# A change to a kernel

A Trainium2 kernel in raw Bass. Each change is traced through the code before it is run; then its result is given, and at the end why.

## The inputs

From the reference program:

~~~python
D_MODEL = 1024
BATCH = 1
SEQ = 512
DEPTH = 4
N_MIXERS = 3
N_NSA = (DEPTH + 2) // 3
N_SGU = (DEPTH + 1) // 3
N_POOL = DEPTH // 3
RMS_EPS = 1e-6
LN_EPS = 1e-5
NEG_INF = -1e30
FORCE_SCORE = 1e9
NSA_HEADS = 16
NSA_KV_GROUPS = 4
NSA_HPG = NSA_HEADS // NSA_KV_GROUPS
NSA_HEAD_DIM = D_MODEL // NSA_HEADS
CMP_BLOCK = 32
CMP_STRIDE = 16
CMP_HIDDEN = 4 * NSA_HEAD_DIM
SEL_BLOCK = 64
SEL_TOPN = 16
WINDOW = 512
NSA_QBLOCK = 64
NSA_IN = NSA_HEADS * NSA_HEAD_DIM + 6 * NSA_KV_GROUPS * NSA_HEAD_DIM + 3 * NSA_HEADS
ROPE_THETA = 500000.0
ROPE_DIM = NSA_HEAD_DIM // 4
SGU_GROUPS = 8
SGU_WIDTH = D_MODEL
SGU_GROUP_DIM = SGU_WIDTH // SGU_GROUPS
SGU_CHUNK = 128
POOL_WINDOWS = (2, 4, 8, 16)
POOL_GROUPS = len(POOL_WINDOWS)
POOL_WIDTH = D_MODEL
POOL_GROUP_DIM = POOL_WIDTH // POOL_GROUPS
FFN_HIDDEN = -(-8 * D_MODEL // (3 * 256)) * 256
kernel_name = 'hybrid_nsa_gmlp_pool_swiglu_trunk'
~~~

The reference program's inputs, by name, type and shape:

~~~text
x: float32 [1, 512, 1024]
positions: int32 [1, 512]
mix_norm: float32 [4, 1024]
ffn_norm: float32 [4, 1024]
final_norm: float32 [1024]
nsa_w_in: float32 [2, 1024, 2608]
nsa_cmp_pos_k: float32 [2, 32, 64]
nsa_cmp_k_w1: float32 [2, 2048, 256]
nsa_cmp_k_w2: float32 [2, 256, 64]
nsa_cmp_pos_v: float32 [2, 32, 64]
nsa_cmp_v_w1: float32 [2, 2048, 256]
nsa_cmp_v_w2: float32 [2, 256, 64]
nsa_w_out: float32 [2, 1024, 1024]
sgu_w_in: float32 [1, 1024, 2048]
sgu_ln_g: float32 [1, 1024]
sgu_ln_b: float32 [1, 1024]
sgu_w_s: float32 [1, 8, 128, 128]
sgu_b_s: float32 [1, 8, 128]
sgu_w_out: float32 [1, 1024, 1024]
pool_w_in: float32 [1, 1024, 1024]
pool_w_grp: float32 [1, 4, 256, 256]
pool_scale: float32 [1, 1024]
pool_w_out: float32 [1, 1024, 1024]
ffn_w_gate_up: float32 [4, 1024, 5632]
ffn_w_down: float32 [4, 2816, 1024]
~~~

## The kernel

This version passes the check below. Parts that the changes do not touch are left out, as marked.

~~~python
from contextlib import ExitStack
import numpy as np
import concourse.bass as bass
from concourse import mybir
F32 = mybir.dt.float32
F32R = mybir.dt.float32r
BF16 = mybir.dt.bfloat16
I32 = mybir.dt.int32
ALU = mybir.AluOpType
ACT = mybir.ActivationFunctionType
AX = mybir.AxisListType
P = 128
S = 512
D = 1024
MT = D // P
TT = S // P
HEADS, GROUPS, DH = 16, 4, 64
NCMP = 32
# ... lines 19 to 21 left out
RING = 4
# ... lines 23 to 29 stand in the diff
MIXERS = (("nsa", 0), ("sgu", 0), ("pool", 0), ("nsa", 1))
MIX_BLOCKS = {"nsa": 38, "sgu": 25, "pool": 18}
FFN_BLOCKS = 2 * HIDDEN_TILES + MT * len(PARTS)
(KC, VC, KS, KWIN, W1K, W1V, W2, Q, GATE, V, NSA_OUT) = (0, 2, 4, 6, 8, 12, 16, 17, 25, 26, 30)
# ... lines 34 to 39 left out
PAR = {}
_at = 0
for _name, _n in (("gn", 9 * MT), ("ln_g", MT), ("ln_b", MT), ("pool_scale", MT), ("pos", 2 * 2 * 16),
                  ("invf", 1), ("anyvalid", 1), ("corr", 4 * POOL_PAD)):
# ... lines 44 to 51 stand in the diff
        self.mix, self.ffn, self.nsa = [], [], []
# ... lines 53 to 66 left out
    def part_block(self, l, p):
        up = self.ffn[l] + sum(2 * n + MT for n in PARTS[:p])
# ... lines 69 to 74 stand in the diff
    with ctx:
        def sb(name, shape, dt):
            return ctx.enter_context(nc.sbuf_tensor(name, shape, dt))
# ... lines 78 to 84 stand in the diff
        w_lo = sb("w_lo", [P, RING, BW], F32R)
        hid_hi = sb("hid_hi", [P, MT, S], F32R)
        hid_lo = sb("hid_lo", [P, MT, S], F32R)
        mix_hi = sb("mix_hi", [P, MT, S], F32R)
        mix_lo = sb("mix_lo", [P, MT, S], F32R)
        big = sb("big", [P, 2 * GROUPS * KCW], F32)
        tmp = sb("tmp", [P, 4, S], F32)
        rstat = sb("rstat", [P, S + 2 * TT], F32)
        vstat = sb("vstat", [P, S + 2 * TT], F32)
        work = sb("work", [P, 2, S], F32)
        work2 = sb("work2", [P, 2, S], F32)
        rope = sb("rope", [P, 2, S], F32)
        sm_hi = sb("sm_hi", [P, GROUPS, 4 * DH], F32R)
        sm_lo = sb("sm_lo", [P, GROUPS, 4 * DH], F32R)
        par = sb("par", [P, PAR_COLS], F32)
        ident = sb("ident", [P, P], F32)
        tril = sb("tril", [P, P], BF16)
        ones = sb("ones", [P, P], F32R)
# ... lines 103 to 109 stand in the diff
        vc_hi = sb("vc_hi", [P, DH], F32R)
# ... lines 111 to 128 stand in the diff
        cm_lo = mix_lo[:, :, :].rearrange("p (v k) t -> p v (k t)", v=2)
        kc2 = big[:, :].rearrange("p (v g t) -> p v g t", v=2, g=GROUPS)
        qf = big[:, 0:MT * S].rearrange("p (m t) -> p m t", m=MT)
# ... lines 132 to 139 left out
        bias_t = work[:, :, :].rearrange("p a b -> p (a b)")
        bs_t = work2[:, :, :].rearrange("p a b -> p (a b)")
# ... lines 142 to 147 stand in the diff
        def tile(t, m):
            return t[:, m, :] if type(m) is int else t[:, bass.ds(m, 1), :].rearrange("p o t -> p (o t)")
        def g_of(n, m):
            return par[:, bass.ds(PAR["gn"] + n * MT + m, 1)]
# ... lines 152 to 159 left out
        taken = sem("taken")
        xs_hi_ready, xs_lo_ready = sem("xs_hi_ready"), sem("xs_lo_ready")
# ... lines 162 to 167 left out
        con_ready, ones_ready, rope_step, rope_sin = (sem(n) for n in (
            "con_ready", "ones_ready", "rope_step", "rope_sin"))
        tab_ready = sem("tab_ready")
        rq_hi_ready, rq_lo_ready, swapped, rot_b, rotated = (sem(n) for n in (
            "rq_hi_ready", "rq_lo_ready", "swapped", "rot_b", "rotated"))
        kc_rows, key_hi_ready, key_lo_ready = sem("kc_rows"), sem("key_hi_ready"), sem("key_lo_ready")
        kc_pad = sem("kc_pad")
# ... lines 175 to 189 stand in the diff
            sem(n) for n in ("ws_masked", "bias_ready", "u_gelu", "mixed", "sv_ready", "mix_full",
                             "mix_hi_ready", "mix_lo_ready"))
        pool_step, d_full, d_hi, d_lo, y_hi, y_lo, z_pad = (sem(n) for n in (
            "pool_step", "d_full", "d_hi", "d_lo", "y_hi", "y_lo", "z_pad"))
        y_out = sem("y_out")
        norm_of_mixer = lambda l: 2 * l
        norm_of_ffn = lambda l: 2 * l + 1
        def wait_past(eng, sem_, value):
            if not (type(value) is int and value <= 0):
                eng.wait_ge(sem_, value)
# ... lines 200 to 224 left out
        def _(gp):
            def squares(n):
# ... lines 227 to 230 left out
                gp.tensor_tensor(work[:, 0, :], x[:, 0, :], x[:, 0, :], ALU.mult).then_inc(sq_step, 1)
                with gp.Fori(1, MT) as m:
                    wait_x(gp, n, m)
                    gp.wait_ge(sq_step, 2 * m + base - 1)
                    gp.tensor_tensor(work2[:, 0, :], tile(x, m), tile(x, m), ALU.mult).then_inc(sq_step, 1)
# ... lines 236 to 256 stand in the diff
                    group(g)
# ... lines 258 to 266 left out
        def _(act):
            def split(b, slot=None):
# ... lines 269 to 271 left out
                act.wait_ge(raw_full[k], 16 * (nth + 1) if nth is not None else (b - k) * 8 + 16)
                if not (type(b) is int and b < RING):
                    act.wait_ge(block_done, b - RING + 1)
                nc.scalar.activation(w_hi[:, slot, :], raw[:, k, :], ACT.Copy).then_inc(w_hi_ready, 1)
            def split_after(b, slot):
# ... lines 277 to 283 stand in the diff
            def root(n):
                act.wait_ge(var_ready, 2 * (n + 1))
                nc.scalar.activation(rstat[:, :], vstat[:, :], ACT.Sqrt).then_inc(std_ready, 1)
# ... lines 287 to 334 left out
            def nsa(l, a):
# ... lines 336 to 405 left out
                for t in range(TT):
# ... lines 407 to 469 stand in the diff
                    group(g)
# ... lines 471 to 521 left out
            nc.scalar.activation(tril[:, :], con[:, CON["tril"]:CON["tril"] + P], ACT.Copy).then_inc(con_ready, 1)
            nc.scalar.activation(swap[:, :], con[:, CON["swap"]:CON["swap"] + P], ACT.Copy).then_inc(con_ready, 1)
            nc.scalar.activation(ident_b[:, :], con[:, CON["ident"]:CON["ident"] + P], ACT.Copy
                                 ).then_inc(con_ready, 1)
            nc.scalar.activation(causal_b[:, :], con[:, CON["causal"]:CON["causal"] + P], ACT.Copy
# ... lines 527 to 533 stand in the diff
            for b in range(AHEAD):
                split(b)
            act.wait_ge(rope_step, ROPE_STEPS)
            nc.scalar.activation(rope[:, 1, :], tmp[:, 1, :], ACT.Sin).then_inc(rope_sin, 1)
            nc.scalar.activation(rope[:, 0, :], tmp[:, 2, :], ACT.Sin).then_inc(rope_sin, 1)
# ... lines 539 to 551 left out
        def _(dve):
# ... lines 553 to 558 left out
                split(b + AHEAD, (slot + AHEAD) % RING)
# ... lines 560 to 566 stand in the diff
                nc.vector.tensor_tensor(sq_lo, work[:, 0, :], f32(sq_hi), ALU.subtract).then_inc(sq_lo_ready, 1)
            def rsqrt_steps(v, y, t, sem_, base):
                nc.vector.reciprocal(y, y).then_inc(sem_, 1)
                dve.wait_ge(sem_, base + 1)
                nc.vector.tensor_tensor(t, y, y, ALU.mult).then_inc(sem_, 1)
# ... lines 572 to 646 left out
            def nsa(l, a):
# ... lines 648 to 759 left out
                split_after(b, slot)
# ... lines 761 to 860 stand in the diff
                for half in range(2):
# ... lines 862 to 993 left out
            angle_step(10, nc.vector.tensor_scalar(turn, ang, float(np.pi / 2), None, ALU.add))
            angle_step(11, nc.vector.tensor_scalar(aux, turn, float(np.pi), -2.0 * float(np.pi), ALU.is_gt,
# ... lines 996 to 1002 stand in the diff
                if kind == "nsa":
# ... lines 1004 to 1017 left out
        def _(pe):
            def mm(out_, w, v, start, stop):
                return nc.tensor.matmul(out_, w, v, start=start, stop=stop)
            def mm3(out_, w, v, start, stop):
                mm(out_, w[0], v[0], start, False)
                mm(out_, w[0], v[1], False, False)
                return mm(out_, w[1], v[0], False, stop)
            def wslot(slot, at, n=P):
                return w_hi[:, slot, at:at + n], w_lo[:, slot, at:at + n]
            def open_block(b):
                pe.wait_ge(w_lo_ready, b + 1)
                if not (type(b) is int and b < RING):
                    pe.wait_ge(taken, b - RING + 1)
            def project(b, slot, nk, mov, ready=None):
                open_block(b)
                for k in range(nk):
                    if ready is not None:
# ... lines 1035 to 1041 stand in the diff
                pe.wait_ge(sq_lo_ready, n + 1)
                if n == 0:
# ... lines 1044 to 1046 left out
                for t in range(TT):
                    mm(bank[5][:, 2 * t:2 * t + 2], sq_hi[:, bass.ts(t, P)], ones[:, 0:2], True, False)
                    last = mm(bank[5][:, 2 * t:2 * t + 2], sq_lo[:, bass.ts(t, P)], ones[:, 0:2], False, True)
# ... lines 1050 to 1083 left out
            def values(b0, banks, free, width=S):
                pe.wait_ge(taken, free)
                for j in range(4):
                    pe.wait_ge(w_lo_ready, b0 + j + 1)
# ... lines 1088 to 1094 stand in the diff
                B = plan.mix[l]
# ... lines 1096 to 1130 left out
                b, slot = B + GATE, (B + GATE) % RING
# ... lines 1132 to 1138 stand in the diff
                attention(l, a)
# ... lines 1140 to 1162 stand in the diff
                            mm(dst[:, bass.ts(j, NCMP)], q, kc_hi[:, bass.ds(g * NCMP, NCMP)], False, False)
                            last = mm(dst[:, bass.ts(j, NCMP)], q, kc_lo[:, bass.ds(g * NCMP, NCMP)], False, j == 3)
                    else:
                        br, j = (r - 1) // 4, (r - 1) % 4
                        q = q_st[:, j, bass.ts(t, P)]
                        width = P * (t + 1)
# ... lines 1169 to 1171 left out
                        mm(dst[:, 0:width], q, keys[1], False, False)
# ... lines 1173 to 1229 stand in the diff
                for k in range(MT):
# ... lines 1231 to 1255 left out
            def pool(l):
# ... lines 1257 to 1262 left out
                for i in range(2):
# ... lines 1264 to 1268 left out
                    for q in range(4):
# ... lines 1270 to 1274 left out
                        for c in range(2):
                            k = 2 * (2 * i + q // 2) + c
                            pe.wait_ge(d_lo, k + 1)
                            last = mm3(bank[q][:, :], wslot(slot, (2 * q + c) * P), hid(k), c == 0, c == 1)
                    last.then_inc(block_done, 1)
# ... lines 1280 to 1286 stand in the diff
                    nsa(l, a)
# ... lines 1288 to 1332 left out
        both = np.stack([gate, lin], axis=1)
# ... lines 1334 to 1343 left out
    def put(name, v, at=0):
# ... lines 1345 to 1358 left out
    half = ROPE_DIM // 2
# ... lines 1360 to 1367 left out
def _consts():
    con = np.zeros((P, CON_COLS), np.float32)
    r = np.arange(P)
    con[:, CON["ident"]:CON["ident"] + P] = np.eye(P)
    half = ROPE_DIM // 2
# ... lines 1373 to 1378 left out
    n = np.arange(P) % NCMP
# ... lines 1380 to 1386 stand in the diff
    from concourse.bass_utils import run_bass_kernel_spmd
    i = {k: np.asarray(v) for k, v in inputs.items()}
    plan = Plan(mixers)
# ... lines 1390 to 1405 left out
~~~

## The check

Each version is built for the chip and then run in the instruction-level simulator with its race detector on. The run must end, and the outputs must be finite and agree with the reference within bounds. A version can fail by a data race, a semaphore race, a deadlock, NaN or inf, wrong values, a read of memory that it has not written, or a refusal by the build. The simulator fills memory that was never written with NaN and refuses most reads of bytes that still belong to an earlier tile.

## Change 1, to the kernel above

~~~diff
--- before.py
+++ after.py
@@ -23,7 +23,6 @@
 RAW = 2
 AHEAD = RING - 1
 KCW = S + 16
-VW = DH + 2
 POOL_PAD = 16
 RMS_EPS, LN_EPS, NEG = 1e-6, 1e-5, -1e30
 ROPE_THETA, ROPE_DIM = 500000.0, 16
@@ -44,8 +43,8 @@
     PAR[_name] = _at
     _at += _n
 PAR_COLS = _at
-CON = {"ident": 0, "swap": 128, "causal": 256, "tril": 384, "cmask": 512, "blk": 512 + TT * P}
-CON_COLS = CON["blk"] + 4
+CON = {"ident": 0, "swap": 128, "causal": 256, "tril": 384, "cmask": 512, "end": 512 + TT * P}
+CON_COLS = CON["end"]
 class Plan:
     def __init__(self, mixers):
         self.mixers = mixers
@@ -69,6 +68,18 @@
         return up, up + 2 * PARTS[p]
     def norm_blocks(self, n):
         return self.out_block(n // 2) if n % 2 else self.part_block(n // 2 - 1, 2)[1]
+UNITS, PACKS = 9 * TT, 5 * TT
+def pack_end(s):
+    if not 0 <= s < UNITS:
+        return None
+    t, r = s // 9, s % 9
+    return 5 * t + r // 2 if r % 2 == 0 else None
+def pack_splits(c):
+    w = P if c % 5 == 0 else 2 * P * (c // 5 + 1)
+    return [(i, min(S, w - S * i)) for i in range(-(-w // S))]
+def splits_before(c):
+    return sum(len(pack_splits(i)) for i in range(c))
+SPLITS = splits_before(PACKS)
 def build(nc, x_in, positions, stream, params, consts, b_s, out, mixers=MIXERS):
     plan = Plan(mixers)
     ctx = ExitStack()
@@ -78,7 +89,7 @@
         def sem(name):
             return ctx.enter_context(nc.semaphore(name))
         x = sb("x", [P, MT, S], F32)
-        xs_hi = sb("xs_hi", [P, MT * S + 64], F32R)
+        xs_hi = sb("xs_hi", [P, MT, S], F32R)
         xs_lo = sb("xs_lo", [P, MT, S], F32R)
         raw = sb("raw", [P, RAW, BW], F32)
         w_hi = sb("w_hi", [P, RING, BW], F32R)
@@ -103,7 +114,6 @@
         swap = sb("swap", [P, P], F32R)
         ident_b = sb("ident_b", [P, P], BF16)
         causal_b = sb("causal_b", [P, P], BF16)
-        blk = sb("blk", [P, 4], F32R)
         cmask_b = sb("cmask_b", [P, TT, P], BF16)
         kc_hi = sb("kc_hi", [P, P], F32R)
         kc_lo = sb("kc_lo", [P, P], F32R)
@@ -111,18 +121,26 @@
         vc_lo = sb("vc_lo", [P, DH], F32R)
         gates = sb("gates", [P, TT, 3, HEADS], F32)
         nmax = sb("nmax", [P, 4, 4], F32)
-        den = sb("den", [P, 3, 4], F32)
-        wgt = sb("wgt", [P, 3, 4], F32)
+        den = sb("den", [P, 4], F32)
+        cden = sb("cden", [P, 2, 4], F32)
         bnst = sb("bnst", [P, TT, 2, 6], F32)
         mv = sb("mv", [P, TT, 2], F32)
         lstd = sb("lstd", [P, 4, TT], F32)
         bank = [ctx.enter_context(nc.psum_tensor(f"bank{i}", [P, S], F32)) for i in range(8)]
-        xh = xs_hi[:, 0:MT * S].rearrange("p (m t) -> p m t", m=MT)
-        val_hi = xs_hi[:, 0:TT * 8 * VW].rearrange("p (t n c) -> p t n c", t=TT, n=8)
-        val_lo = xs_hi[:, TT * 8 * VW:TT * 8 * (VW + DH)].rearrange("p (t n c) -> p t n c", t=TT, n=8)
-        q_st = xs_lo[:, 0:4, :]
-        pt_hi = xs_lo[:, 4:6, :]
-        pt_lo = xs_lo[:, 6:8, :]
+        q_st = xs_hi[:, 0:4, :]
+        q_by_half = q_st.rearrange("p (jj h) t -> p h jj t", h=2)
+        vs_hi = xs_hi[:, 4:6, :].rearrange("p a (k c) -> p (a k) c", k=2).rearrange(
+            "p t (b h d) -> p t b h d", b=2, h=2)
+        vs_lo = xs_hi[:, 6:8, :].rearrange("p a (k c) -> p (a k) c", k=2).rearrange(
+            "p t (b h d) -> p t b h d", b=2, h=2)
+        pt_hi = xs_lo[:, 0:4, :]
+        pt_lo = xs_lo[:, 4:8, :]
+        val = tmp
+        prob = [w[:, k, :] for w in (work, work2) for k in range(2)]
+        vcr_hi = sm_hi[:, 2:3, :].rearrange("p o (g d) -> p (o g) d", g=GROUPS)
+        vcr_lo = sm_lo[:, 2:3, :].rearrange("p o (g d) -> p (o g) d", g=GROUPS)
+        vcs_hi = sm_hi[:, 0:2, :].rearrange("p a (k h d) -> p (a k) h d", k=2, h=2)
+        vcs_lo = sm_lo[:, 0:2, :].rearrange("p a (k h d) -> p (a k) h d", k=2, h=2)
         key_hi = hid_hi[:, :, :].rearrange("p (r g) t -> p r g t", r=2)
         key_lo = hid_lo[:, :, :].rearrange("p (r g) t -> p r g t", r=2)
         cm_hi = mix_hi[:, :, :].rearrange("p (v k) t -> p v (k t)", v=2)
@@ -142,6 +160,7 @@
         v_hi = hid_hi[:, :, :].rearrange("p m t -> p (m t)").rearrange("p (t c) -> p t c", t=TT)
         v_lo = hid_lo[:, :, :].rearrange("p m t -> p (m t)").rearrange("p (t c) -> p t c", t=TT)
         con = big[:, 0:CON_COLS]
+        diag = vstat[:, 0:4 * P].rearrange("p (k n) -> p k n", k=4)
         rrow, rcol = rstat[:, 0:S], rstat[:, S:S + 2 * TT].rearrange("p (t c) -> p t c", c=2)
         def f32(ap):
             return ap.bitcast(F32)
@@ -175,15 +194,16 @@
         cm_full, cm_hi_ready, cm_lo_ready = sem("cm_full"), sem("cm_hi_ready"), sem("cm_lo_ready")
         ch_full, ch_hi_ready = sem("ch_full"), sem("ch_hi_ready")
         kcmp_hi, vcmp_full, vcmp_hi, vcmp_lo = (sem(n) for n in ("kcmp_hi", "vcmp_full", "vcmp_hi", "vcmp_lo"))
-        vcb_zero, vcb_hi, vcb_lo, val_ones, val_hi_ready = (sem(n) for n in (
-            "vcb_zero", "vcb_hi", "vcb_lo", "val_ones", "val_hi_ready"))
+        vcr_ready, vcs_zero = sem("vcr_ready"), sem("vcs_zero")
         gate_ready = sem("gate_ready")
         q_hi_ready, q_lo_ready = sem("q_hi_ready"), sem("q_lo_ready")
-        score_ready, max_ready, prob_ready, prob_t, pt_hi_ready, pt_lo_ready, pv_done = (sem(n) for n in (
-            "score_ready", "max_ready", "prob_ready", "prob_t", "pt_hi_ready", "pt_lo_ready", "pv_done"))
-        cmax_ready = sem("cmax_ready")
-        o_step, den_step, o_sum, o_full, ot_ready, ot_hi_ready, ot_lo_ready = (sem(n) for n in (
-            "o_step", "den_step", "o_sum", "o_full", "ot_ready", "ot_hi_ready", "ot_lo_ready"))
+        score_ready, max_ready, cmax_ready, prob_ready, csum_ready, recip_ready = (sem(n) for n in (
+            "score_ready", "max_ready", "cmax_ready", "prob_ready", "csum_ready", "recip_ready"))
+        cwgt_ready, diag_ready = sem("cwgt_ready"), sem("diag_ready")
+        prob_t, pt_hi_ready, pt_lo_ready, pv_done = (sem(n) for n in (
+            "prob_t", "pt_hi_ready", "pt_lo_ready", "pv_done"))
+        vs_hi_ready, vs_lo_ready, vcs_hi_ready, vcs_lo_ready, o_hi_ready, o_lo_ready = (sem(n) for n in (
+            "vs_hi_ready", "vs_lo_ready", "vcs_hi_ready", "vcs_lo_ready", "o_hi_ready", "o_lo_ready"))
         v_gelu, ln_step, ln_var, ln_std, vn_ready, vn_hi, vn_lo = (sem(n) for n in (
             "v_gelu", "ln_step", "ln_var", "ln_std", "vn_ready", "vn_hi", "vn_lo"))
         ws_masked, bias_ready, u_gelu, mixed, sv_ready, mix_full, mix_hi_ready, mix_lo_ready = (
@@ -236,21 +256,36 @@
                     gp.wait_ge(sq_step, 2 * m + base)
                     gp.tensor_tensor(work[:, 0, :], work[:, 0, :], work2[:, 0, :], ALU.add).then_inc(sq_step, 1)
             def nsa(l, a):
+                gp.wait_ge(vcmp_lo, a + 1)
+                for g in range(GROUPS):
+                    for j in range(4):
+                        for dst, src in ((vcr_hi, vc_hi), (vcr_lo, vc_lo)):
+                            nc.gpsimd.tensor_copy(dst[32 * j:32 * j + 32, g, :], f32(src[32 * g:32 * g + 32, :])
+                                                  ).then_inc(vcr_ready, 1)
                 gp.wait_ge(block_done, plan.mix[l] + GATE)
                 gp.wait_ge(swapped, 14 * (a + 1))
-                gp.memset(sm_hi[:, :, :].bitcast(F32), 0.0).then_inc(vcb_zero, 1)
-                gp.memset(sm_lo[:, :, :].bitcast(F32), 0.0).then_inc(vcb_zero, 1)
+                gp.wait_ge(vcr_ready, 32 * (a + 1))
+                gp.memset(sm_hi[:, 0:2, :].bitcast(F32), 0.0).then_inc(vcs_zero, 1)
+                gp.memset(sm_lo[:, 0:2, :].bitcast(F32), 0.0).then_inc(vcs_zero, 1)
                 def group(g):
-                    for t in range(TT):
-                        e = g * TT + (16 * a + t)
-                        gp.wait_ge(o_step, 3 * e + 2)
-                        gp.tensor_tensor(tmp[:, 3, 0:256], work[:, 0, 0:256], work[:, 0, 256:512], ALU.add
-                                         ).then_inc(o_sum, 1)
-                        gp.wait_ge(o_sum, e + 1)
-                        gp.wait_ge(o_step, 3 * e + 3)
-                        wait_past(gp, ot_ready, e)
-                        gp.tensor_tensor(work2[:, 0, 0:256], tmp[:, 3, 0:256], work[:, 1, 0:256], ALU.add
-                                         ).then_inc(o_full, 1)
+                    for s in range(UNITS):
+                        t, r = s // 9, s % 9
+                        u = g * UNITS + (TT * UNITS * a + s)
+                        if r == 0:
+                            e = g * TT + (16 * a + t)
+                            gp.wait_ge(recip_ready, u + 1)
+                            nc.gpsimd.tensor_tensor(cden[:, 1, :], gates[:, t, 0, bass.ds(g * 4, 4)], cden[:, 0, :],
+                                                    ALU.mult).then_inc(cwgt_ready, 1)
+                            gp.wait_ge(cwgt_ready, e + 1)
+                            pc = prob[s % 4][:, 0:P].rearrange("p (j n) -> p j n", j=4)
+                            nc.gpsimd.tensor_tensor(pc, pc, cden[:, 1, :].unsqueeze(2).broadcast_to([P, 4, NCMP]),
+                                                    ALU.mult).then_inc(diag_ready, 1)
+                        else:
+                            gp.wait_ge(recip_ready, u + 1)
+                            head = bass.ds(g * 4 + (r - 1) % 4, 1)
+                            nc.gpsimd.tensor_scalar(diag[:, s % 4, :], ident[:, :],
+                                                    gates[:, t, 1 + (r - 1) // 4, head], den[:, s % 4:s % 4 + 1],
+                                                    ALU.mult, ALU.mult).then_inc(diag_ready, 1)
                 if a == 0:
                     group(0)
                 with gp.Fori(1 if a == 0 else 0, GROUPS) as g:
@@ -277,7 +312,7 @@
                 split(b + AHEAD, (slot + AHEAD) % RING)
             def xs_high(n, m):
                 wait_x(act, n, m)
-                nc.scalar.activation(tile(xh, m), tile(x, m), ACT.Copy, scale=g_of(n, m)).then_inc(xs_hi_ready, 1)
+                nc.scalar.activation(tile(xs_hi, m), tile(x, m), ACT.Copy, scale=g_of(n, m)).then_inc(xs_hi_ready, 1)
             def sum_split(n):
                 act.wait_ge(sq_step, (2 * MT - 1) * (n + 1))
                 nc.scalar.activation(sq_hi, work[:, 0, :], ACT.Copy).then_inc(sq_hi_ready, 1)
@@ -407,63 +442,62 @@
                     nc.scalar.activation(gates[:, t, :, :].rearrange("p a b -> p (a b)"),
                                          bank[slot][:, 48 * t:48 * t + 48], ACT.Sigmoid,
                                          scale=rcol[:, t, 0:1]).then_inc(gate_ready, 1)
-                act.wait_ge(vcb_zero, 2 * (a + 1))
-                act.wait_ge(vcmp_hi, a + 1)
-                for g in range(GROUPS):
-                    for j in range(4):
-                        nc.scalar.activation(sm_hi[32 * j:32 * j + 32, g, DH * j:DH * j + DH],
-                                             f32(vc_hi[32 * g:32 * g + 32, :]), ACT.Copy).then_inc(vcb_hi, 1)
                 for j in range(4):
                     split_after(B + V + j, (B + V + j) % RING)
                 act.wait_ge(block_done, B + V + 4)
-                for t in range(TT):
-                    nc.scalar.activation(val_hi[:, t, :, 0:DH],
-                                         bank[(B + V + t) % RING][:, :].rearrange("p (n c) -> p n c", c=DH),
-                                         ACT.Copy, scale=rcol[:, t, 0:1]).then_inc(val_hi_ready, 1)
-                attention(a)
+                attention(l, a)
                 out_projection(l)
-            def attention(a):
+            def attention(l, a):
+                def stage_high(g, t):
+                    for h in range(2):
+                        nc.scalar.activation(q_by_half[64 * h:64 * h + 64, h, :, bass.ts(t, P)],
+                                             qf[64 * h:64 * h + 64, bass.ds(g * 2, 2), bass.ts(t, P)],
+                                             ACT.Copy, scale=DH ** -0.5).then_inc(q_hi_ready, 1)
+                    act.wait_ge(taken, plan.mix[l] + V + t + 1)
+                    for br in range(2):
+                        v = val[:, t, bass.ds((g + 4 * br) * DH, DH)].unsqueeze(1).broadcast_to([P, 2, DH])
+                        nc.scalar.activation(vs_hi[:, t, br, :, :], v, ACT.Copy).then_inc(vs_hi_ready, 1)
                 def group(g):
-                    u0 = g * 36
+                    wait_past(act, pv_done, g * PACKS + TT * PACKS * a)
+                    stage_high(g, 0)
+                    act.wait_ge(vcr_ready, 32 * (a + 1))
+                    act.wait_ge(vcs_zero, 2 * (a + 1))
                     for j in range(4):
-                        h = 64 * (j % 2)
-                        wait_past(act, pv_done, u0 + 144 * a)
-                        nc.scalar.activation(q_st[h:h + 64, j:j + 1, :], qf[h:h + 64, bass.ds(g * 2 + j // 2, 1), :],
-                                             ACT.Copy, scale=DH ** -0.5).then_inc(q_hi_ready, 1)
-                    for s in range(36 + 8):
-                        if 0 <= s - 2 < 36:
-                            k = s - 2
-                            u = u0 + (144 * a + k)
-                            width = P if k % 9 == 0 else P * (k // 9 + 1)
-                            act.wait_ge(prob_t, u + 1)
-                            if not (a == 0 and k < 2):
-                                wait_past(act, pv_done, u - 1)
-                            else:
-                                wait_past(act, pv_done, u0)
-                            nc.scalar.activation(pt_hi[:, k % 2, 0:width], bank[2 + k % 2][:, 0:width], ACT.Copy
-                                                 ).then_inc(pt_hi_ready, 1)
-                        if s < 36:
-                            u = u0 + (144 * a + s)
+                        row = slice(NCMP * j, NCMP * j + NCMP)
+                        vc = f32(vcr_hi[row, bass.ds(g, 1), :]).broadcast_to([NCMP, 2, DH])
+                        nc.scalar.activation(vcs_hi[row, j, :, :], vc, ACT.Copy).then_inc(vcs_hi_ready, 1)
+                    for s in range(UNITS + 5):
+                        if s < UNITS:
+                            u = g * UNITS + (TT * UNITS * a + s)
                             width = P if s % 9 == 0 else P * (s // 9 + 1)
                             act.wait_ge(max_ready, u + 1)
-                            if a == 0 and s < 3:
-                                wait_past(act, prob_t, u0)
-                            else:
-                                wait_past(act, prob_t, u - 2)
                             if s % 9 == 0:
-                                nc.scalar.activation(tmp[:, s % 3, 0:P], tmp[:, s % 3, 0:P], ACT.Exp
+                                nc.scalar.activation(prob[s % 4][:, 0:P], prob[s % 4][:, 0:P], ACT.Exp
                                                      ).then_inc(prob_ready, 1)
                             else:
-                                nc.scalar.activation(tmp[:, s % 3, 0:width], bank[s % 2][:, 0:width], ACT.Exp,
-                                                     bias=nmax[:, s % 4, 0:1]).then_inc(prob_ready, 1)
-                        if s % 9 == 7 and s >= 16:
-                            t = (s - 16) // 9
-                            e = g * TT + (16 * a + t)
-                            act.wait_ge(ot_ready, e + 1)
-                            nc.scalar.activation(
-                                mix_hi[:, bass.ds(g * 2, 2), bass.ts(t, P)],
-                                bank[7][:, 0:256].rearrange("p (j q) -> p j q", j=2), ACT.Copy
-                            ).then_inc(ot_hi_ready, 1)
+                                wait_past(act, prob_t, u - 3)
+                                nc.scalar.activation(prob[s % 4][:, 0:width], bank[s % 2][:, 0:width], ACT.Exp,
+                                                     bias=nmax[:, s % 4, 0:1], accum_out=den[:, s % 4:s % 4 + 1]
+                                                     ).then_inc(prob_ready, 1)
+                        c = pack_end(s - 2)
+                        if c is not None:
+                            act.wait_ge(prob_t, g * UNITS + (TT * UNITS * a + s - 1))
+                            wait_past(act, pv_done, g * PACKS + (TT * PACKS * a + c - 1))
+                            for i, w in pack_splits(c):
+                                k = 2 * (c % 2) + i
+                                nc.scalar.activation(pt_hi[:, k, 0:w], bank[2 + k][:, 0:w], ACT.Copy
+                                                     ).then_inc(pt_hi_ready, 1)
+                        if s % 9 == 5 and s < 9 * (TT - 1):
+                            stage_high(g, s // 9 + 1)
+                        if s % 9 == 4 and s >= 13:
+                            t = (s - 13) // 9
+                            act.wait_ge(pv_done, g * PACKS + (TT * PACKS * a + 5 * (t + 1)))
+                            for h in range(2):
+                                nc.scalar.activation(
+                                    mix_hi[64 * h:64 * h + 64, bass.ds(g * 2, 2), bass.ts(t, P)],
+                                    bank[6 + t % 2][64 * h:64 * h + 64, :].rearrange(
+                                        "p (jj h q) -> p h jj q", jj=2, h=2)[:, h, :, :], ACT.Copy
+                                ).then_inc(o_hi_ready, 1)
                 if a == 0:
                     group(0)
                 with act.Fori(1 if a == 0 else 0, GROUPS) as g:
@@ -527,7 +561,6 @@
                                  ).then_inc(con_ready, 1)
             nc.scalar.activation(cmask_b[:, :, :].rearrange("p a b -> p (a b)"),
                                  con[:, CON["cmask"]:CON["cmask"] + TT * P], ACT.Copy).then_inc(con_ready, 1)
-            nc.scalar.activation(blk[:, :], con[:, CON["blk"]:CON["blk"] + 4], ACT.Copy).then_inc(con_ready, 1)
             act.wait_ge(par_full, 16)
             for m in range(MT):
                 xs_high(0, m)
@@ -560,7 +593,7 @@
             def xs_low(n, m, at):
                 dve.wait_ge(xs_hi_ready, at + 1)
                 nc.vector.scalar_tensor_tensor(out=tile(xs_lo, m), in0=tile(x, m), scalar=g_of(n, m),
-                                               in1=f32(tile(xh, m)), op0=ALU.mult, op1=ALU.subtract
+                                               in1=f32(tile(xs_hi, m)), op0=ALU.mult, op1=ALU.subtract
                                                ).then_inc(xs_lo_ready, 1)
             def sum_split(n):
                 dve.wait_ge(sq_hi_ready, n + 1)
@@ -761,100 +794,89 @@
                 dve.wait_ge(gate_ready, 4 * (a + 1))
                 nc.vector.tensor_scalar(gates[:, 0, 0, :], gates[:, 0, 0, :], col("anyvalid", 0), None, ALU.mult
                                         ).then_inc(taken, 1)
-                dve.wait_ge(vcb_zero, 2 * (a + 1))
-                dve.wait_ge(vcmp_lo, a + 1)
-                for g in range(GROUPS):
-                    for j in range(4):
-                        nc.vector.tensor_copy(sm_lo[32 * j:32 * j + 32, g, DH * j:DH * j + DH],
-                                              f32(vc_lo[32 * g:32 * g + 32, :])).then_inc(vcb_lo, 1)
                 for j in range(4):
                     split_after(B + V + j, (B + V + j) % RING)
                 dve.wait_ge(block_done, B + V + 4)
-                nc.vector.memset(f32(val_hi[:, :, :, DH:DH + 1]), 1.0).then_inc(val_ones, 1)
-                nc.vector.memset(f32(val_hi[:, :, :, DH + 1:DH + 2]), 0.0).then_inc(val_ones, 1)
                 for t in range(TT):
-                    dve.wait_ge(val_hi_ready, 4 * a + t + 1)
-                    psum = bank[(B + V + t) % RING][:, :].rearrange("p (n c) -> p n c", c=DH)
-                    nc.vector.scalar_tensor_tensor(out=val_lo[:, t, :, :], in0=psum, scalar=rcol[:, t, 0:1],
-                                                   in1=f32(val_hi[:, t, :, 0:DH]), op0=ALU.mult,
-                                                   op1=ALU.subtract).then_inc(taken, 1)
-                attention(a)
+                    nc.vector.tensor_scalar(val[:, t, :], bank[(B + V + t) % RING][:, :], rcol[:, t, 0:1], None,
+                                            ALU.mult).then_inc(taken, 1)
+                attention(l, a)
                 out_projection(l)
-            def attention(a):
+            def attention(l, a):
+                def stage_low(g, t):
+                    for h in range(2):
+                        dve.wait_ge(q_hi_ready, g * 2 * TT + (8 * TT * a + 2 * t + h + 1))
+                        nc.vector.scalar_tensor_tensor(
+                            out=q_by_half[64 - 64 * h:128 - 64 * h, h, :, bass.ts(t, P)],
+                            in0=qf[64 * h:64 * h + 64, bass.ds(g * 2, 2), bass.ts(t, P)], scalar=DH ** -0.5,
+                            in1=f32(q_by_half[64 * h:64 * h + 64, h, :, bass.ts(t, P)]), op0=ALU.mult,
+                            op1=ALU.subtract).then_inc(q_lo_ready, 1)
+                    for br in range(2):
+                        dve.wait_ge(vs_hi_ready, g * 2 * TT + (8 * TT * a + 2 * t + br + 1))
+                        v = val[:, t, bass.ds((g + 4 * br) * DH, DH)].unsqueeze(1).broadcast_to([P, 2, DH])
+                        nc.vector.tensor_tensor(vs_lo[:, t, br, :, :], v, f32(vs_hi[:, t, br, :, :]), ALU.subtract
+                                                ).then_inc(vs_lo_ready, 1)
                 def group(g):
-                    u0 = g * 36
+                    stage_low(g, 0)
+                    dve.wait_ge(vcs_hi_ready, g * 4 + (16 * a + 4))
                     for j in range(4):
-                        h = 64 * (j % 2)
-                        dve.wait_ge(q_hi_ready, g * 4 + (16 * a + j + 1))
-                        nc.vector.scalar_tensor_tensor(
-                            out=q_st[64 - h:128 - h, j:j + 1, :], in0=qf[h:h + 64, bass.ds(g * 2 + j // 2, 1), :],
-                            scalar=DH ** -0.5, in1=f32(q_st[h:h + 64, j:j + 1, :]), op0=ALU.mult, op1=ALU.subtract
-                        ).then_inc(q_lo_ready, 1)
-                    for s in range(36 + 8):
-                        if s < 36:
-                            u = u0 + (144 * a + s)
+                        row = slice(NCMP * j, NCMP * j + NCMP)
+                        vc = f32(vcr_lo[row, bass.ds(g, 1), :]).broadcast_to([NCMP, 2, DH])
+                        nc.vector.tensor_copy(vcs_lo[row, j, :, :], vc).then_inc(vcs_lo_ready, 1)
+                    for s in range(UNITS + 5):
+                        if s < UNITS:
+                            u = g * UNITS + (TT * UNITS * a + s)
                             width = P if s % 9 == 0 else P * (s // 9 + 1)
                             dve.wait_ge(score_ready, u + 1)
                             if s % 9 == 0:
                                 sc = bank[s % 2][:, 0:P].rearrange("p (j n) -> p j n", j=4)
-                                e = g * TT + (16 * a + s // 9)
                                 nc.vector.tensor_reduce(nmax[:, s % 4, :], sc, AX.X, ALU.max, negate=True
                                                         ).then_inc(cmax_ready, 1)
-                                dve.wait_ge(cmax_ready, e + 1)
-                                if a == 0 and s < 3:
-                                    wait_past(dve, prob_t, u0)
-                                else:
-                                    wait_past(dve, prob_t, u - 2)
+                                dve.wait_ge(cmax_ready, g * TT + (16 * a + s // 9 + 1))
+                                wait_past(dve, prob_t, u - 3)
                                 nc.vector.tensor_tensor(
-                                    tmp[:, s % 3, 0:P].rearrange("p (j n) -> p j n", j=4), sc,
+                                    prob[s % 4][:, 0:P].rearrange("p (j n) -> p j n", j=4), sc,
                                     nmax[:, s % 4, :].unsqueeze(2).broadcast_to([P, 4, NCMP]), ALU.add
                                 ).then_inc(max_ready, 1)
                             else:
                                 nc.vector.tensor_reduce(nmax[:, s % 4, 0:1], bank[s % 2][:, 0:width], AX.X,
                                                         ALU.max, negate=True).then_inc(max_ready, 1)
-                        if 0 <= s - 2 < 36:
-                            k = s - 2
-                            u = u0 + (144 * a + k)
-                            width = P if k % 9 == 0 else P * (k // 9 + 1)
-                            dve.wait_ge(pt_hi_ready, u + 1)
-                            nc.vector.tensor_tensor(pt_lo[:, k % 2, 0:width], bank[2 + k % 2][:, 0:width],
-                                                    f32(pt_hi[:, k % 2, 0:width]), ALU.subtract
-                                                    ).then_inc(pt_lo_ready, 1)
-                        if s >= 12 and (s - 12) % 9 == 0:
-                            evacuate(a, g, (s - 12) // 9)
-                        if s % 9 == 7 and s >= 16:
-                            t = (s - 16) // 9
-                            e = g * TT + (16 * a + t)
-                            dve.wait_ge(ot_hi_ready, e + 1)
-                            nc.vector.tensor_tensor(
-                                mix_lo[:, bass.ds(g * 2, 2), bass.ts(t, P)],
-                                bank[7][:, 0:256].rearrange("p (j q) -> p j q", j=2),
-                                f32(mix_hi[:, bass.ds(g * 2, 2), bass.ts(t, P)]), ALU.subtract
-                            ).then_inc(ot_lo_ready, 1)
+                        if 1 <= s <= UNITS:
+                            dve.wait_ge(prob_ready, g * UNITS + (TT * UNITS * a + s))
+                            if s % 9 == 1:
+                                e = g * TT + (16 * a + s // 9)
+                                wait_past(dve, cwgt_ready, e)
+                                nc.vector.tensor_reduce(
+                                    cden[:, 0, :], prob[(s - 1) % 4][:, 0:P].rearrange("p (j n) -> p j n", j=4),
+                                    AX.X, ALU.add).then_inc(csum_ready, 1)
+                                dve.wait_ge(csum_ready, e + 1)
+                                nc.vector.reciprocal(cden[:, 0, :], cden[:, 0, :]).then_inc(recip_ready, 1)
+                            else:
+                                d = den[:, (s - 1) % 4:(s - 1) % 4 + 1]
+                                nc.vector.reciprocal(d, d).then_inc(recip_ready, 1)
+                        c = pack_end(s - 2)
+                        if c is not None:
+                            for i, w in pack_splits(c):
+                                k = 2 * (c % 2) + i
+                                dve.wait_ge(pt_hi_ready, g * SPLITS + (TT * SPLITS * a + splits_before(c) + i + 1))
+                                nc.vector.tensor_tensor(pt_lo[:, k, 0:w], bank[2 + k][:, 0:w], f32(pt_hi[:, k, 0:w]),
+                                                        ALU.subtract).then_inc(pt_lo_ready, 1)
+                        if s % 9 == 5 and s < 9 * (TT - 1):
+                            stage_low(g, s // 9 + 1)
+                        if s % 9 == 4 and s >= 13:
+                            t = (s - 13) // 9
+                            for h in range(2):
+                                dve.wait_ge(o_hi_ready, g * 2 * TT + (8 * TT * a + 2 * t + h + 1))
+                                half = slice(64 * h, 64 * h + 64)
+                                nc.vector.tensor_tensor(
+                                    mix_lo[half, bass.ds(g * 2, 2), bass.ts(t, P)],
+                                    bank[6 + t % 2][half, :].rearrange("p (jj h q) -> p h jj q", jj=2, h=2)[:, h, :, :],
+                                    f32(mix_hi[half, bass.ds(g * 2, 2), bass.ts(t, P)]), ALU.subtract
+                                ).then_inc(o_lo_ready, 1)
                 if a == 0:
                     group(0)
                 with dve.Fori(1 if a == 0 else 0, GROUPS) as g:
                     group(g)
-            def evacuate(a, g, t):
-                e = g * TT + (16 * a + t)
-                dve.wait_ge(pv_done, g * 36 + (144 * a + 9 * (t + 1)))
-                heads = [bank[4 + r][:, 0:4 * VW].rearrange("p (j c) -> p j c", c=VW) for r in range(2)]
-                nc.vector.reciprocal(den[:, 0, :], bank[6][:, 256:260]).then_inc(den_step, 1)
-                nc.vector.reciprocal(den[:, 1, :], heads[0][:, :, DH]).then_inc(den_step, 1)
-                nc.vector.reciprocal(den[:, 2, :], heads[1][:, :, DH]).then_inc(den_step, 1)
-                dve.wait_ge(den_step, e * 4 + 3)
-                nc.vector.tensor_tensor(wgt[:, :, :], den[:, :, :], gates[:, t, :, bass.ds(g * 4, 4)], ALU.mult
-                                        ).then_inc(den_step, 1)
-                dve.wait_ge(den_step, e * 4 + 4)
-                wait_past(dve, o_full, e)
-                wide = [wgt[:, r, :].unsqueeze(2).broadcast_to([P, 4, DH]) for r in range(3)]
-                terms = [work[:, 1, 0:256], work[:, 0, 0:256], work[:, 0, 256:512]]
-                for r in (1, 2):
-                    nc.vector.tensor_tensor(terms[r].rearrange("p (j c) -> p j c", c=DH), heads[r - 1][:, :, 0:DH],
-                                            wide[r], ALU.mult).then_inc(o_step, 1)
-                nc.vector.tensor_tensor(terms[0].rearrange("p (j c) -> p j c", c=DH),
-                                        bank[6][:, 0:256].rearrange("p (j c) -> p j c", c=DH), wide[0], ALU.mult
-                                        ).then_inc(o_step, 1)
             def sgu(l):
                 B = plan.mix[l]
                 sum_split(norm_of_mixer(l))
@@ -996,7 +1018,7 @@
                                                    ALU.mult))
             angle_step(12, nc.vector.tensor_tensor(turn, turn, aux, ALU.add))
             angle_step(13, nc.vector.tensor_scalar(turn, turn, PI_F, -PI_F, ALU.min, ALU.max))
-            dve.wait_ge(con_ready, 7)
+            dve.wait_ge(con_ready, 6)
             dve.wait_ge(rope_sin, 2)
             a = 0
             for l, (kind, _) in enumerate(plan.mixers):
@@ -1035,7 +1057,7 @@
                         pe.wait_ge(ready[0], ready[1] + k + 1)
                     last = mm3(bank[slot][:, :], wslot(slot, k * P), mov(k), k == 0, k == nk - 1)
                 last.then_inc(block_done, 1)
-            xs = lambda k: (xh[:, k, :], xs_lo[:, k, :])
+            xs = lambda k: (xs_hi[:, k, :], xs_lo[:, k, :])
             hid = lambda k: (hid_hi[:, k, :], hid_lo[:, k, :])
             mix = lambda k: (mix_hi[:, k, :], mix_lo[:, k, :])
             def norm(n):
@@ -1088,7 +1110,7 @@
                     for kk in range(2):
                         k = 2 * j + kk
                         for t in range(TT):
-                            x_t = (xh[:, k, bass.ts(t, P)], xs_lo[:, k, bass.ts(t, P)])
+                            x_t = (xs_hi[:, k, bass.ts(t, P)], xs_lo[:, k, bass.ts(t, P)])
                             last = mm3(bank[banks[t]][:, :], x_t, wslot((b0 + j) % RING, kk * S, S), k == 0, k == 7)
                     last.then_inc(block_done, 1)
             def nsa(l, a):
@@ -1132,7 +1154,7 @@
                 open_block(b)
                 for t in range(TT):
                     for k in range(MT):
-                        last = mm3(bank[slot][:, 48 * t:48 * t + 48], (xh[:, k, bass.ts(t, P)], xs_lo[:, k, bass.ts(t, P)]),
+                        last = mm3(bank[slot][:, 48 * t:48 * t + 48], (xs_hi[:, k, bass.ts(t, P)], xs_lo[:, k, bass.ts(t, P)]),
                                    wslot(slot, k * 48, 48), k == 0, k == MT - 1)
                 last.then_inc(block_done, 1)
                 values(B + V, [(B + V + t) % RING for t in range(TT)], B + V)
@@ -1140,23 +1162,15 @@
                 out_projection(l)
             def attention(l, a):
                 pe.wait_ge(taken, plan.mix[l] + NSA_OUT)
-                pe.wait_ge(val_ones, 2 * (a + 1))
                 pe.wait_ge(key_hi_ready, 16 * (a + 1))
                 pe.wait_ge(key_lo_ready, 16 * (a + 1))
-                pe.wait_ge(vcb_hi, 16 * (a + 1))
-                pe.wait_ge(vcb_lo, 16 * (a + 1))
-                pe.wait_ge(con_ready, 7)
                 def scores(g, s):
                     t, r = s // 9, s % 9
                     dst = bank[s % 2]
-                    u = g * 36 + (144 * a + s)
-                    if a == 0 and s < 2:
-                        wait_past(pe, prob_ready, g * 36)
-                    else:
-                        wait_past(pe, prob_ready, u - 1)
-                    if s == 0:
-                        pe.wait_ge(q_lo_ready, g * 4 + (16 * a + 4))
+                    u = g * UNITS + (TT * UNITS * a + s)
+                    wait_past(pe, prob_ready, u - 1)
                     if r == 0:
+                        pe.wait_ge(q_lo_ready, g * 2 * TT + (8 * TT * a + 2 * (t + 1)))
                         mm(dst[:, 0:P], ident_b[:, :], cmask_b[:, t, :], True, False)
                         for j in range(4):
                             q = q_st[:, j, bass.ts(t, P)]
@@ -1173,57 +1187,54 @@
                         last = mm(dst[:, bass.ts(t, P)], ident_b[:, :], causal_b[:, :], False, True)
                     last.then_inc(score_ready, 1)
                 def turn(g, s):
-                    u = g * 36 + (144 * a + s)
-                    pe.wait_ge(prob_ready, u + 1)
-                    if a == 0 and s < 2:
-                        wait_past(pe, pt_lo_ready, g * 36)
+                    t, r = s // 9, s % 9
+                    c = 5 * t + (r + 1) // 2
+                    pe.wait_ge(diag_ready, g * UNITS + (TT * UNITS * a + s + 1))
+                    if r == 0 or r % 2:
+                        before = splits_before(c - 1) if c else splits_before(PACKS - 1) - SPLITS
+                        wait_past(pe, pt_lo_ready, g * SPLITS + (TT * SPLITS * a + before))
+                    if r == 0:
+                        last = nc.tensor.transpose(bank[2 + 2 * (c % 2)][:, 0:P], prob[s % 4][:, 0:P], ident[:, :])
                     else:
-                        wait_past(pe, pt_lo_ready, u - 1)
-                    for kb in range(1 if s % 9 == 0 else s // 9 + 1):
-                        last = nc.tensor.transpose(bank[2 + s % 2][:, bass.ts(kb, P)],
-                                                   tmp[:, s % 3, bass.ts(kb, P)], ident[:, :])
+                        for kb in range(t + 1):
+                            at = 2 * P * (kb % 2) + P * ((r - 1) % 2)
+                            last = mm(bank[2 + 2 * (c % 2) + kb // 2][:, at:at + P], prob[s % 4][:, bass.ts(kb, P)],
+                                      diag[:, s % 4, :], True, True)
                     last.then_inc(prob_t, 1)
-                def products(g, s):
-                    t, r = s // 9, s % 9
-                    pe.wait_ge(pt_lo_ready, g * 36 + (144 * a + s + 1))
-                    if r == 0:
-                        wait_past(pe, o_step, g * 12 + (48 * a + 3 * t))
-                        p = (pt_hi[:, s % 2, 0:P], pt_lo[:, s % 2, 0:P])
-                        v = [m[:, bass.ds(g, 1), :].rearrange("p o c -> p (o c)") for m in (sm_hi, sm_lo)]
-                        mm3(bank[6][:, 0:256], p, v, True, True)
-                        mm(bank[6][:, 256:260], p[0], blk[:, :], True, False)
-                        last = mm(bank[6][:, 256:260], p[1], blk[:, :], False, True)
+                def products(g, c):
+                    t, p = c // 5, c % 5
+                    k = 2 * (c % 2)
+                    pe.wait_ge(pt_lo_ready, g * SPLITS + (TT * SPLITS * a + splits_before(c + 1)))
+                    if p == 0:
+                        wait_past(pe, o_lo_ready, g * 2 * TT + (8 * TT * a + 2 * (t - 1)))
+                        if t == 0:
+                            pe.wait_ge(vcs_lo_ready, g * 4 + (16 * a + 4))
+                        for j in range(4):
+                            v = [m[:, j, :, :].rearrange("p h d -> p (h d)") for m in (vcs_hi, vcs_lo)]
+                            last = mm3(bank[6 + t % 2][:, bass.ts(j, P)], v, (pt_hi[:, k, 0:P], pt_lo[:, k, 0:P]),
+                                       j == 0, False)
                     else:
-                        br, j = (r - 1) // 4, (r - 1) % 4
-                        o = bank[4 + br][:, j * VW:(j + 1) * VW]
+                        br, pair = (p - 1) // 2, (p - 1) % 2
+                        if p == 1:
+                            pe.wait_ge(vs_lo_ready, g * 2 * TT + (8 * TT * a + 2 * (t + 1)))
                         for kb in range(t + 1):
-                            vh, vl = [v[:, kb, bass.ds(g + 4 * br, 1), :].rearrange("p o c -> p (o c)")
-                                      for v in (val_hi, val_lo)]
-                            mm(o, pt_hi[:, s % 2, bass.ts(kb, P)], vh, kb == 0, False)
-                            mm(o[:, 0:DH], pt_hi[:, s % 2, bass.ts(kb, P)], vl, False, False)
-                            last = mm(o, pt_lo[:, s % 2, bass.ts(kb, P)], vh, False, kb == t)
+                            v = [m[:, kb, br, :, :].rearrange("p h d -> p (h d)") for m in (vs_hi, vs_lo)]
+                            pt = [m[:, k + kb // 2, bass.ts(kb % 2, 2 * P)] for m in (pt_hi, pt_lo)]
+                            last = mm3(bank[6 + t % 2][:, bass.ts(pair, 2 * P)], v, pt, False, br == 1 and pair == 1 and kb == t)
                     last.then_inc(pv_done, 1)
                 def group(g):
-                    for s in range(36 + 8):
-                        if s < 36:
+                    for s in range(UNITS + 4):
+                        if s < UNITS:
                             scores(g, s)
-                        if 0 <= s - 2 < 36:
+                        if 0 <= s - 2 < UNITS:
                             turn(g, s - 2)
-                        if 0 <= s - 3 < 36:
-                            products(g, s - 3)
-                        if s >= 15 and (s - 15) % 9 == 0:
-                            e = g * TT + (16 * a + (s - 15) // 9)
-                            pe.wait_ge(o_full, e + 1)
-                            wait_past(pe, ot_lo_ready, e)
-                            for j in range(2):
-                                last = nc.tensor.transpose(bank[7][:, bass.ts(j, P)], work2[:, 0, bass.ts(j, P)],
-                                                           ident[:, :])
-                            last.then_inc(ot_ready, 1)
+                        if pack_end(s - 4) is not None:
+                            products(g, pack_end(s - 4))
                 if a == 0:
                     group(0)
                 with pe.Fori(1 if a == 0 else 0, GROUPS) as g:
                     group(g)
-                pe.wait_ge(ot_lo_ready, 16 * (a + 1))
+                pe.wait_ge(o_lo_ready, 8 * TT * (a + 1))
             def sgu(l):
                 B = plan.mix[l]
                 n = norm_of_mixer(l)
@@ -1280,7 +1291,7 @@
                 pe.wait_ge(taken, B + POOL_OUT)
                 pe.wait_ge(y_lo, 6)
                 out_projection(l)
-            pe.wait_ge(con_ready, 7)
+            pe.wait_ge(con_ready, 6)
             a = 0
             for l, (kind, _) in enumerate(plan.mixers):
                 if kind == "nsa":
@@ -1380,7 +1391,6 @@
     for t in range(TT):
         ok = (16 * n[None, :] + 31 <= P * t + r[:, None]) & (n[None, :] < 31)
         con[:, CON["cmask"] + P * t:CON["cmask"] + P * (t + 1)] = np.where(ok, 0.0, NEG)
-    con[:, CON["blk"]:CON["blk"] + 4] = (r[:, None] // NCMP == np.arange(4)[None, :])
     return con
 def kernel(mixers=MIXERS, **inputs):
     import concourse.bacc as bacc
~~~

### Trace

1. Hunks in order.
   - `VW`, `blk` and the `CON` entry go.
   - `UNITS`=36, `PACKS`=20, `pack_end`, `pack_splits` and `SPLITS` arrive.
   - `xs_hi` becomes [P,MT,S]; `den` shrinks; `cden` is new.
   - New views: `q_st`/`vs_*` on xs_hi, `pt_*` on xs_lo, `val` on tmp, `prob` on work/work2, `vcr_*`/`vcs_*` on sm, `diag` on vstat.
   - Semaphores are renamed.
   - Pool copies vc rows, zeroes vcs, scales compressed probabilities and builds diagonals.
   - ACT stages q/v, exponentiates with `accum_out`, splits packs and evacuates banks 6/7. DVE does the low halves, maxima, sums and reciprocals.
   - PE turns units into banks 2-5 and accumulates in banks 6/7. `con_ready` goes from 7 to 6.

2. Constants. One increment on `con_ready` is removed (blk) and both printed 7s become 6. `CON_COLS` is 512+512=1024, and `big` has 2*4*528=4224 columns. SBUF use shrinks.

3. Pack arithmetic. r=0,2,4,6,8 end packs 5t+0..4. `turn` uses c=5t+(r+1)//2: r=1,2 give 1 and r=7,8 give 4, so they agree. Widths: t=0 128/256, t=1 128/512, t=2 128/768 (two splits), t=3 128/1024 (two). SPLITS=5+5+9+9=28. A block kb lands in bank 2+2(c%2)+kb//2 at 256*(kb%2)+128*((r-1)%2). `products` reads `k + kb // 2`, `bass.ts(kb % 2, 2 * P)`, the same place.

4. Can banks 2-5 be overwritten early? A pack start waits `pt_lo_ready` for `splits_before(c - 1)`, so packs through c-2 are drained. For c=0 the value is splits_before(19)-28=-2, so group 1 waits for 26: pack 18 of the previous group, same parity because PACKS is even. Pack 19 lives in the other pair. In `pt_hi`, the wait `pv_done` c-1 covers pack c-2. Closed.

5. The ring `prob`, four slots. ACT waits `prob_t` u-3 before a plain exp, meaning units through s-4 are turned; for a compressed unit DVE makes that wait before writing. `diag` slot s%4: Pool waits `recip_ready` u+1, which DVE raises after `prob_ready`, which ACT raised after `prob_t` u-3. The old reader is finished. `den` slot reuse rests on the same chain. `nmax` slot: scores(s) waited for prob_ready u-1, later than unit s-4. `cden[:, 0]` is guarded by `wait_past(dve, cwgt_ready, e)`, and the in-place reciprocal waits on `csum_ready`.

6. Pool operands. All are in SBUF: ident, gates, den, prob. Both pointer scalars of `tensor_scalar` are fp32. `cden[:, 1]` is read after `cwgt_ready` e+1, a semaphore wait. `prob` is complete for the PE because `diag_ready` follows.

7. The matrix arithmetic. `mm(..., prob, diag)` gives prob.T @ diag, so column q is scaled by gate/den of query q. That is the normalised transposed probability. Each has start and stop True; the skill's PSUM page says first_mm clears bits and not data, so neighbours in the bank survive.

8. Accumulation in bank 6+t%2. Only j=0's first matmul has start True, on columns 0:128; it clears the whole bank's bits for all four quadrants (M=128). j=1..3 with start False meet clear bits on their first write and overwrite; the branches then add. Pairs: p=1 and 3 write heads 0,1 at 0:256, p=2 and 4 heads 2,3 at 256:512. Evacuation reads `(jj h q)`, head 2jj+h on partitions 64h, into mix tile 2g+jj. The duplicated v (h=0,1) supplies both halves. Heads land right.

9. Bank 6/7 reuse: `o_lo_ready` 2(t-1). For t=0 of group 1 the value is 8-2=6, evacuations through t=2, bank 6's last. For t=1 it is 8. Closed. ACT reads partitions 64-127 (h=1) while DVE may read 0-63 of the same bank. Is that a collision? The skill's PSUM page states that different quadrants of one bank run clean, and the two ranges are different quadrants.

10. Staging. q_hi count per group is 2*TT=8, per layer 32=8*TT; `q_lo_ready` 2(t+1) is awaited by scores at r=0. Stages fire at s=5,14,23 for t=1,2,3, before units 9,18,27. Overwriting q_st and vs for group g follows `wait_past(act, pv_done, g * PACKS + ...)`, all 20 packs of the previous group; DVE inherits it through `q_hi_ready`. q_hi of head parity h is on half h and q_lo on the opposite half, disjoint. Each low op's in0 and in1 start at the same 64h.

11. Is `val` ready when ACT reads it? `act.wait_ge(taken, plan.mix[l] + V + t + 1)`: the gate block brings taken to B+26=B+V, and each val tile adds one. Matches. DVE writes tmp after gate_ready and block_done B+V+4, when ACT's rotation work is past in program order. tmp's other users are partly left out.

12. vcr and vcs. Pool copies 4*4*2=32, matching `32 * (a + 1)`. vcr is row 2 of sm and the memset covers rows 0:2, so they are disjoint. The copy runs before the swapped wait, while query rotations may still use sm. Would those touch row 2? The defining lines (rotation staging) are left out; the printed split of the two waits suggests rows 0:2 only. vcs waits for `vcs_zero` and `vcr_ready`. Row blocks 32j of vcs[:, j] hold vc of group g and the rest stays zero, so head j sees only its 32 compressed probabilities.

13. Deadlock walk, step 13. PE step 12 issues pack 4's products (unit 8), which need pt_lo from DVE step 10. ACT at 13 waits pv_done 5, then DVE waits o_hi. PE scores(13) needs prob_ready 12, from ACT step 11. No cycle. Middle trip, pack ending at s-2: ACT step s waits prob_t s-1, PE turn(s-2), which needs diag from Pool, after DVE step s-1. Fine. Last: unit 35, pack 19, ACT/DVE step 37, PE step 39, evacuation step 40 with pv_done 20; loops reach 40 and 39. Group 1 starts after pv_done 20, reachable without any ACT step past 37.

14. Phase end. PE waits `o_lo_ready` 32 per layer=8 per group*4. The next xs_hi writer, ACT, already waited pv_done 20 of the last group. work/work2 return to use during out_projection, whose lines are left out, and vstat after it, but PE's last reads precede its o_lo wait.

15. Weighing. No certain fault appears. The riskiest new accesses are the early Pool write of vcr into sm row 2, which rests on unseen aliases, and the diagonal ring, closed by ACT's `wait_past(act, prob_t, u - 3)`. Counts, parities and lags all agree, so a pass is the forecast, with a race on sm as the remaining possibility.

Verdict before the run: it passes the check (chance of passing: 79 in 100).

### Result

The version passed the check.

## Why change 1 passed

A near version failed with a data race:

~~~text
RaceCondition: Serialization hazard (Pool instruction with Q7 core 0 writing SBUF partitions 32-47 then Pool instruction with Q7 core 2 writing SBUF partitions 32-47): the earlier instruction is Pool instruction #48 and engine Pool is only synchronized with Pool instructions through #20 when the current instruction issues; two Q7 cores both reading, or both writing, the same 16 SBUF partitions at the same time can corrupt data and hang the Pool engine (seen on trn2 hardware). Make the Pool engine wait for the earlier instruction's completion before it issues the current one.
Earlier instruction:
[cut]
~~~

From that version to this one:

~~~diff
--- before.py
+++ after.py
@@ -265,4 +265,5 @@
                 gp.wait_ge(block_done, plan.mix[l] + GATE)
                 gp.wait_ge(swapped, 14 * (a + 1))
+                gp.wait_ge(vcr_ready, 32 * (a + 1))
                 gp.memset(sm_hi[:, 0:2, :].bitcast(F32), 0.0).then_inc(vcs_zero, 1)
                 gp.memset(sm_lo[:, 0:2, :].bitcast(F32), 0.0).then_inc(vcs_zero, 1)
~~~

The easiest place to break was the Pool sequence in `nsa`. Each `tensor_copy` to `dst[32 * j:32 * j + 32, g, :]` spans 32 partitions, so it uses Q7 cores 0 and 1. With j=1 the start partition is 32, and core 0 writes 32-47. The following `gp.memset(sm_hi[:, 0:2, :]...)` starts at 0, so core 2 writes 32-47.

The bytes are disjoint: row 2 of `sm_hi` against rows 0:2. The message's rule concerns two cores on the same 16 partitions, whichever bytes they touch. The copies do not clash with one another, since cores 0 and 1 take the same halves each time.

The near version differs by one line, `gp.wait_ge(vcr_ready, 32 * (a + 1))`. Its message gives core 0 then core 2, both writing 32-47, with Pool synchronized only through #20 while the earlier instruction is #48. The pair is likely a j=1 copy and a memset. The waits on `block_done` and `swapped` do not count the copies. The restored wait covers all 4*4*2 = 32 of them. The rule comes from the message; the core count from the start partition is a settled fact. The Trainium skill's GPSIMD page says only that consecutive Pool instructions are no barrier between cores.

On a chip. No chip run of this version is shown, and a pass in the simulator leaves that open.

The trace in hindsight. The forecast was right, but the decisive risk was passed over. Step 12 counted 4*4*2=32 copies and closed the memset with "vcr is row 2 of sm and the memset covers rows 0:2, so they are disjoint". That is true of bytes and does not answer two cores on partitions 32-47. It gave the `vcr_ready` wait only to vcs, not to the Pool's own memset. Step 6 checked Pool ordering only for `cden`. The recount of 28 splits, the bank 6/7 waits and the deadlock walk agrees with the code. Step 2 miscounts slightly: the diff shows three waits for `con_ready` at 7, of which two become 6 and the third, in the PE's `attention`, is deleted. Steps 11, 12 and 14 leaned on left-out lines, and step 12 guessed which rows the rotations use. The pass settles the `sm`, `tmp`, `work` and `vstat` alias doubts for the simulator only.

To carry over. When a change adds Pool operations on partition slices that start above 0 beside full-height ones, work out each Q7 core's partitions from the operand's start, and look for a completion wait between them even where the bytes are disjoint.
